# A change to a kernel

A Trainium2 kernel in Tile. Each change is traced through the code before it is run; then its result is given, and at the end why.

## The inputs

From the reference program:

~~~python
D_MODEL = 2048
BATCH = 1
SEQ = 512
DEPTH = 1
N_MIXERS = 2
GRID_W = 64
NA_HEADS = 16
NA_HEAD_DIM = D_MODEL // NA_HEADS
WIN_H = 8
WIN_W = 16
ML_PROJ_FACTOR = 2
ML_INNER = ML_PROJ_FACTOR * D_MODEL
ML_HEADS = 4
ML_HEAD_DIM = ML_INNER // ML_HEADS
ML_QKV_BLOCK = 4
ML_CONV_K = 4
ML_CHUNK = 64
MLP_HIDDEN = 4 * D_MODEL
RMS_EPS = 1e-6
LN_EPS = 1e-5
kernel_name = 'hybrid_natten_mlstm_encoder'
_drawn_inputs = setup_inputs
def setup_inputs(seed: int = 0) -> dict:
    key = jax.random.key(seed)
    ks = iter(jax.random.split(key, 32))
    nrm = lambda shape, s: jax.random.normal(next(ks), shape, jnp.float32) * s
    n_a = (DEPTH + N_MIXERS - 1) // N_MIXERS
    n_m = DEPTH // N_MIXERS
    D, I, NH = D_MODEL, ML_INNER, ML_HEADS
    f_bias = jnp.tile(jnp.linspace(3.0, 6.0, NH, dtype=jnp.float32), 2)
    return {
        'x': nrm((BATCH, SEQ, D), 1.0),
        'norm_mix': 1.0 + nrm((DEPTH, D), 0.02),
        'norm_mlp': 1.0 + nrm((DEPTH, D), 0.02),
        'na_w_qkv': nrm((n_a, D, 3 * D), D ** -0.5),
        'na_q_gain': 1.0 + nrm((n_a, NA_HEAD_DIM), 0.02),
        'na_k_gain': 1.0 + nrm((n_a, NA_HEAD_DIM), 0.02),
        'na_rel_bias': nrm((n_a, NA_HEADS, 2 * WIN_H - 1, 2 * WIN_W - 1), 0.1),
        'na_w_o': nrm((n_a, D, D), D ** -0.5),
        'ml_w_up': nrm((n_m, D, 2 * I), D ** -0.5),
        'ml_conv_w': nrm((n_m, ML_CONV_K, I), ML_CONV_K ** -0.5),
        'ml_conv_b': nrm((n_m, I), 0.02),
        'ml_w_q': nrm((n_m, I // ML_QKV_BLOCK, ML_QKV_BLOCK, ML_QKV_BLOCK), ML_QKV_BLOCK ** -0.5),
        'ml_w_k': nrm((n_m, I // ML_QKV_BLOCK, ML_QKV_BLOCK, ML_QKV_BLOCK), ML_QKV_BLOCK ** -0.5),
        'ml_w_v': nrm((n_m, I // ML_QKV_BLOCK, ML_QKV_BLOCK, ML_QKV_BLOCK), ML_QKV_BLOCK ** -0.5),
        'ml_w_ig': nrm((n_m, 3 * I, 2 * NH), (3 * I) ** -0.5),
        'ml_b_ig': nrm((n_m, 2 * NH), 0.1),
        'ml_w_fg': nrm((n_m, 3 * I, 2 * NH), (3 * I) ** -0.5),
        'ml_b_fg': f_bias[None, :] + nrm((n_m, 2 * NH), 0.1),
        'ml_out_norm': 1.0 + nrm((n_m, I), 0.02),
        'ml_skip': 1.0 + nrm((n_m, I), 0.02),
        'ml_w_down': nrm((n_m, I, D), I ** -0.5),
        'mlp_w1': nrm((DEPTH, D, MLP_HIDDEN), D ** -0.5),
        'mlp_w2': nrm((DEPTH, MLP_HIDDEN, D), MLP_HIDDEN ** -0.5),
    }
def setup_inputs(seed=0):
    import zlib
    import numpy as np
    out = dict(_drawn_inputs(seed))
    spreads = {}
    factors = {'norm_mix': 8.0,
     'norm_mlp': 8.889,
     'na_q_gain': 8.0,
     'na_k_gain': 8.0,
     'na_rel_bias': 3.809}
    for name, (base, spread) in spreads.items():
        noise = np.random.default_rng([zlib.crc32(name.encode()), seed]).standard_normal(out[name].shape)
        drawn = base * np.exp(spread * noise) if base else spread * noise
        out[name] = __import__('jax').numpy.asarray(drawn.astype(out[name].dtype))
    for name, factor in factors.items():
        out[name] = (out[name] * factor).astype(out[name].dtype)
    return out
~~~

## The kernel

This version passes the check below.

~~~python
from contextlib import ExitStack
import numpy as np
import concourse.bass as bass
import concourse.tile as tile
from concourse import mybir
from concourse.masks import make_identity
from concourse._compat import with_exitstack
F32 = mybir.dt.float32
F32R = mybir.dt.float32r
AF = mybir.ActivationFunctionType
ALU = mybir.AluOpType
AX = mybir.AxisListType
P = 128
T = 512
D = 2048
KT = D // P
ROWS, COLS = 8, 64
HEADS = 16
WIN_W = 16
HID = 8192
NCH = HID // D
QB = 4
CPB = COLS // QB
KW = 256
KSTART = (0, 64, 192, 256)
BOFF = (16, 8, 8, 0)
VOFF = (0, 128, 64, 192, 320, 256, 384)
VTILE = ((0, 1), (2, 3), (3, 4), (5, 6))
BW = 48 * ROWS
EPS = 1e-6
SCALE = float(P) ** -0.5
NEG = -3.0e38
def window_masks():
    m = np.full((QB, P, KW), NEG, np.float32)
    for b in range(QB):
        for cl in range(CPB):
            c = b * CPB + cl
            c0 = min(max(c - WIN_W // 2, 0), COLS - WIN_W)
            k0 = c0 - KSTART[b] // ROWS
            m[b, cl * ROWS:(cl + 1) * ROWS, k0 * ROWS:(k0 + WIN_W) * ROWS] = 0.0
    return m
@with_exitstack
def natten_mlp_kernel(ctx, tc, x, norm_mix, norm_mlp, w_qkv, q_gain, k_gain, bias, masks, w_o, w1, w2, out):
    nc = tc.nc
    const = ctx.enter_context(tc.tile_pool(name="const", bufs=1))
    act = ctx.enter_context(tc.tile_pool(name="act", bufs=16))
    res = ctx.enter_context(tc.tile_pool(name="res", bufs=16))
    work = ctx.enter_context(tc.tile_pool(name="work", bufs=32))
    raw = ctx.enter_context(tc.tile_pool(name="raw", bufs=2))
    hl = ctx.enter_context(tc.tile_pool(name="hl", bufs=4))
    small = ctx.enter_context(tc.tile_pool(name="small", bufs=4))
    pmm = ctx.enter_context(tc.tile_pool(name="pmm", bufs=3, space=bass.MemoryType.PSUM))
    pat = ctx.enter_context(tc.tile_pool(name="pat", bufs=5, space=bass.MemoryType.PSUM))
    def wtile(name, dt=F32):
        return work.tile([P, T], dt, tag="w", name=name)
    def bank(name):
        return pat.tile([P, T], F32, tag="b", name=name)
    ident = const.tile([P, P], F32, name="ident")
    make_identity(nc, ident)
    ones = const.tile([P, P], F32, name="ones")
    nc.vector.memset(ones, 1.0 / P)
    ones_r = const.tile([P, P], F32R, name="ones_r")
    nc.vector.tensor_copy(out=ones_r, in_=ones)
    onesd = const.tile([P, P], F32, name="onesd")
    nc.vector.memset(onesd, 1.0 / D)
    onesd_r = const.tile([P, P], F32R, name="onesd_r")
    nc.vector.tensor_copy(out=onesd_r, in_=onesd)
    eps = const.tile([P, 1], F32, name="eps")
    nc.vector.memset(eps, EPS)
    g_mix = const.tile([P, KT], F32, name="g_mix")
    g_mlp = const.tile([P, KT], F32, name="g_mlp")
    g_q = const.tile([P, 1], F32, name="g_q")
    g_k = const.tile([P, 1], F32, name="g_k")
    for dst, src in ((g_mix, norm_mix), (g_mlp, norm_mlp), (g_q, q_gain), (g_k, k_gain)):
        nc.gpsimd.dma_start(out=dst, in_=src.rearrange("(k p) -> p k", p=P))
    x_v = x.rearrange("(r j c) d -> j c r d", r=ROWS, j=QB)
    out_v = out.rearrange("(r j c) d -> j c r d", r=ROWS, j=QB)
    def load_x(n):
        t = raw.tile([P, QB, T], F32, tag="raw", name=f"x_{n}")
        for j in range(QB):
            nc.scalar.dma_start(out=t[:, j, :], in_=x_v[j, :, :, n * T:(n + 1) * T])
        return t
    def transposed(src, cols, name):
        ps = bank(name)
        for j in range(QB):
            nc.tensor.transpose(out=ps[:, j * P:(j + 1) * P], in_=src[:, j, cols], identity=ident)
        return ps
    def split(src, name):
        h = wtile(f"{name}h", F32R)
        l = wtile(f"{name}l", F32R)
        nc.scalar.activation(h, src, AF.Copy)
        nc.vector.tensor_tensor(out=l, in0=src, in1=h.bitcast(F32), op=ALU.subtract)
        return h, l
    def load_w(src, name):
        t = raw.tile([P, KT, P], F32, tag="raw", name=f"w_{name}")
        nc.sync.dma_start(out=t, in_=src.rearrange("(k p) n -> p k n", p=P))
        parts = []
        for i in range(4):
            h = hl.tile([P, 4, P], F32R, tag="wh", name=f"wh_{name}_{i}")
            l = hl.tile([P, 4, P], F32R, tag="wl", name=f"wl_{name}_{i}")
            s = t[:, 4 * i:4 * i + 4, :]
            nc.scalar.activation(h, s, AF.Copy)
            nc.vector.tensor_tensor(out=l, in0=s, in1=h.bitcast(F32), op=ALU.subtract)
            parts.append((h, l))
        return parts
    def product(src, a, name):
        w = load_w(src, name)
        ps = pmm.tile([P, T], F32, tag="mm", name=f"mm_{name}")
        for k in range(KT):
            h, l = w[k // 4]
            ah, al = a[k]
            nc.tensor.matmul(out=ps, lhsT=h[:, k % 4, :], rhs=ah, start=(k == 0), stop=False)
            nc.tensor.matmul(out=ps, lhsT=h[:, k % 4, :], rhs=al, start=False, stop=False)
            nc.tensor.matmul(out=ps, lhsT=l[:, k % 4, :], rhs=ah, start=False, stop=(k == KT - 1))
        return ps
    def rsqrt_mean(sq, ones_t, name, pool_out=None):
        sh, sl = split(sq, f"sq_{name}")
        ms = bank(f"ms_{name}")
        nc.tensor.matmul(out=ms, lhsT=ones_t, rhs=sh, start=True, stop=False)
        nc.tensor.matmul(out=ms, lhsT=ones_t, rhs=sl, start=False, stop=True)
        ln = wtile(f"ln_{name}")
        nc.scalar.activation(ln, ms, AF.Ln, bias=eps)
        y = wtile(f"y_{name}")
        nc.scalar.activation(y, ln, AF.Exp, scale=-0.5)
        u = wtile(f"u_{name}")
        nc.vector.scalar_tensor_tensor(out=u, in0=y, scalar=-0.5, in1=y, op0=ALU.mult, op1=ALU.mult)
        v = wtile(f"v_{name}")
        nc.vector.scalar_tensor_tensor(out=v, in0=ms, scalar=eps, in1=u, op0=ALU.add, op1=ALU.mult)
        r = pool_out if pool_out is not None else wtile(f"r_{name}")
        nc.vector.scalar_tensor_tensor(out=r, in0=v, scalar=1.5, in1=y, op0=ALU.add, op1=ALU.mult)
        return r
    xa = []
    sqa = const.tile([P, T], F32, name="sqa")
    for n in range(4):
        t = load_x(n)
        for m in range(4):
            k = 4 * n + m
            ps = transposed(t, slice(m * P, (m + 1) * P), f"xt_{k}")
            h = act.tile([P, T], F32R, tag="h", name=f"xh_{k}")
            l = act.tile([P, T], F32R, tag="l", name=f"xl_{k}")
            nc.scalar.activation(h, ps, AF.Copy, scale=g_mix[:, k:k + 1])
            nc.vector.scalar_tensor_tensor(out=l, in0=ps, scalar=g_mix[:, k:k + 1], in1=h.bitcast(F32),
                                           op0=ALU.mult, op1=ALU.subtract)
            if k == 0:
                nc.scalar.activation(sqa, ps, AF.Square)
            else:
                sq = wtile(f"xsq_{k}")
                nc.scalar.activation(sq, ps, AF.Square)
                nc.gpsimd.tensor_tensor(out=sqa, in0=sqa, in1=sq, op=ALU.add)
            xa.append((h, l))
    rstd = const.tile([P, T], F32, name="rstd")
    rsqrt_mean(sqa, onesd_r, "x", rstd)
    mask = [wtile(f"mask_{i}") for i in range(2)]
    for i in range(2):
        nc.gpsimd.dma_start(out=mask[i].rearrange("p (b k) -> p b k", b=2),
                            in_=masks[2 * i:2 * i + 2].rearrange("b p k -> p b k"))
    def qk_head(h, off, gain, name):
        ps = product(w_qkv[:, off + h * P:off + (h + 1) * P], xa, f"{name}{h}")
        q = wtile(f"{name}_{h}")
        nc.vector.tensor_tensor(out=q, in0=ps, in1=rstd, op=ALU.mult)
        sq = wtile(f"{name}s_{h}")
        nc.scalar.activation(sq, q, AF.Square)
        r = rsqrt_mean(sq, ones_r, f"{name}{h}")
        qn = wtile(f"{name}n_{h}")
        nc.vector.scalar_tensor_tensor(out=qn, in0=q, scalar=gain, in1=r, op0=ALU.mult, op1=ALU.mult)
        return split(qn, f"{name}n_{h}")
    def v_head(h):
        ps = product(w_qkv[:, 2 * D + h * P:2 * D + (h + 1) * P], xa, f"v{h}")
        vt = wtile(f"vt_{h}")
        nc.vector.tensor_tensor(out=vt, in0=ps, in1=rstd, op=ALU.mult)
        parts = []
        for g in range(2):
            offs = VOFF[4 * g:4 * g + 4]
            n = len(offs) * P
            pv = bank(f"pv_{h}_{g}")
            for i, o in enumerate(offs):
                nc.tensor.transpose(out=pv[:, i * P:(i + 1) * P], in_=vt[:, o:o + P], identity=ident)
            vh = wtile(f"vh_{h}_{g}", F32R)
            vl = wtile(f"vl_{h}_{g}", F32R)
            nc.scalar.activation(vh[:, :n], pv[:, :n], AF.Copy)
            nc.vector.tensor_tensor(out=vl[:, :n], in0=pv[:, :n], in1=vh[:, :n].bitcast(F32), op=ALU.subtract)
            parts.append((vh, vl))
        return parts
    def attend(h, q, k, v):
        bt = wtile(f"bt_{h}")
        nc.gpsimd.dma_start(out=bt[:, :BW], in_=bias[h])
        o = bank(f"o_{h}")
        for pr in range(2):
            bm = wtile(f"bm_{h}_{pr}")
            for i in range(2):
                b = 2 * pr + i
                nc.vector.tensor_tensor(out=bm[:, i * KW:(i + 1) * KW], in0=mask[pr][:, i * KW:(i + 1) * KW],
                                        in1=bt[:, BOFF[b] * ROWS:BOFF[b] * ROWS + KW], op=ALU.add)
            s = bank(f"s_{h}_{pr}")
            for i in range(2):
                b = 2 * pr + i
                qs, ks, os = slice(b * P, (b + 1) * P), slice(KSTART[b], KSTART[b] + KW), slice(i * KW, (i + 1) * KW)
                nc.tensor.matmul(out=s[:, os], lhsT=q[0][:, qs], rhs=k[0][:, ks], start=True, stop=False)
                nc.tensor.matmul(out=s[:, os], lhsT=q[0][:, qs], rhs=k[1][:, ks], start=False, stop=False)
                nc.tensor.matmul(out=s[:, os], lhsT=q[1][:, qs], rhs=k[0][:, ks], start=False, stop=True)
            t = wtile(f"t_{h}_{pr}")
            nc.vector.scalar_tensor_tensor(out=t, in0=s, scalar=SCALE, in1=bm, op0=ALU.mult, op1=ALU.add)
            nm = small.tile([P, 2], F32, tag="nm", name=f"nm_{h}_{pr}")
            nc.vector.tensor_reduce(out=nm, in_=t.rearrange("p (b k) -> p b k", b=2), axis=AX.X, op=ALU.max, negate=True)
            sm = small.tile([P, 2], F32, tag="sm", name=f"sm_{h}_{pr}")
            e = wtile(f"e_{h}_{pr}")
            for i in range(2):
                nc.scalar.activation(e[:, i * KW:(i + 1) * KW], t[:, i * KW:(i + 1) * KW], AF.Exp,
                                     bias=nm[:, i:i + 1], accum_out=sm[:, i:i + 1])
            rs = small.tile([P, 2], F32, tag="rs", name=f"rs_{h}_{pr}")
            nc.vector.reciprocal(out=rs, in_=sm)
            p = wtile(f"p_{h}_{pr}")
            for i in range(2):
                nc.vector.tensor_scalar(out=p[:, i * KW:(i + 1) * KW], in0=e[:, i * KW:(i + 1) * KW],
                                        scalar1=rs[:, i:i + 1], scalar2=None, op0=ALU.mult)
            pt = bank(f"pt_{h}_{pr}")
            for i in range(4):
                nc.tensor.transpose(out=pt[:, i * P:(i + 1) * P], in_=p[:, i * P:(i + 1) * P], identity=ident)
            ph = wtile(f"ph_{h}_{pr}", F32R)
            pl = wtile(f"pl_{h}_{pr}", F32R)
            nc.scalar.activation(ph, pt, AF.Copy)
            nc.vector.tensor_tensor(out=pl, in0=pt, in1=ph.bitcast(F32), op=ALU.subtract)
            for i in range(2):
                b = 2 * pr + i
                qs = slice(b * P, (b + 1) * P)
                for n in range(2):
                    vi = VTILE[b][n]
                    vh, vl = (z[:, (vi % 4) * P:(vi % 4 + 1) * P] for z in v[vi // 4])
                    ks = slice((2 * i + n) * P, (2 * i + n + 1) * P)
                    nc.tensor.matmul(out=o[:, qs], lhsT=vh, rhs=ph[:, ks], start=(n == 0), stop=False)
                    nc.tensor.matmul(out=o[:, qs], lhsT=vh, rhs=pl[:, ks], start=False, stop=False)
                    nc.tensor.matmul(out=o[:, qs], lhsT=vl, rhs=ph[:, ks], start=False, stop=(n == 1))
        r = res.tile([P, T], F32, tag="r", name=f"at_{h}")
        nc.scalar.activation(r, o, AF.Copy)
        return r
    heads = []
    for h in range(HEADS):
        q = qk_head(h, 0, g_q, "q")
        k = qk_head(h, D, g_k, "k")
        v = v_head(h)
        heads.append(attend(h, q, k, v))
    oa = [split(heads[h], f"oa_{h}") for h in range(HEADS)]
    xb = []
    acc = []
    for f in range(KT):
        if f % 4 == 0:
            xr = load_x(f // 4)
        ps = product(w_o[:, f * P:(f + 1) * P], oa, f"o{f}")
        px = transposed(xr, slice((f % 4) * P, (f % 4 + 1) * P), f"xr_{f}")
        xt = small.tile([P, T], F32, tag="xt", name=f"xr_{f}", bufs=1)
        nc.scalar.activation(xt, px, AF.Copy)
        a = res.tile([P, T], F32, tag="r", name=f"acc_{f}")
        nc.vector.tensor_tensor(out=a, in0=ps, in1=xt, op=ALU.add)
        if f == 0:
            nc.scalar.activation(sqa, a, AF.Square)
        else:
            sq = small.tile([P, T], F32, tag="xt", name=f"asq_{f}", bufs=1)
            nc.scalar.activation(sq, a, AF.Square)
            nc.gpsimd.tensor_tensor(out=sqa, in0=sqa, in1=sq, op=ALU.add)
        h = act.tile([P, T], F32R, tag="h", name=f"ah_{f}")
        l = act.tile([P, T], F32R, tag="l", name=f"al_{f}")
        nc.scalar.activation(h, a, AF.Copy, scale=g_mlp[:, f:f + 1])
        nc.vector.scalar_tensor_tensor(out=l, in0=a, scalar=g_mlp[:, f:f + 1], in1=h.bitcast(F32),
                                       op0=ALU.mult, op1=ALU.subtract)
        xb.append((h, l))
        acc.append(a)
    rstd2 = const.tile([P, T], F32, name="rstd2")
    for c in range(NCH):
        ha = []
        for n in range(KT):
            col = (c * KT + n) * P
            ps = product(w1[:, col:col + P], xb, f"h{c}_{n}")
            if c == 0 and n == 0:
                rsqrt_mean(sqa, onesd_r, "a", rstd2)
            z = small.tile([P, T], F32, tag="z", name=f"z_{c}_{n}", bufs=2)
            nc.vector.scalar_tensor_tensor(out=z, in0=ps, scalar=0.0, in1=rstd2, op0=ALU.max, op1=ALU.mult)
            nc.scalar.activation(z, z, AF.Square)
            ha.append(split(z, f"ha_{c}_{n}"))
        for f in range(KT):
            ps = product(w2[c * D:(c + 1) * D, f * P:(f + 1) * P], ha, f"y{c}_{f}")
            nc.vector.tensor_tensor(out=acc[f], in0=acc[f], in1=ps, op=ALU.add)
            if c == NCH - 1:
                py = bank(f"py_{f}")
                for j in range(QB):
                    nc.tensor.transpose(out=py[:, j * P:(j + 1) * P], in_=acc[f][:, j * P:(j + 1) * P], identity=ident)
                y = small.tile([P, QB, P], F32, tag="z", name=f"yo_{f}", bufs=2)
                nc.scalar.activation(y.rearrange("p j d -> p (j d)"), py, AF.Copy)
                for j in range(QB):
                    nc.scalar.dma_start(out=out_v[j, :, :, f * P:(f + 1) * P], in_=y[:, j, :])
def kernel(**inputs):
    import concourse.bacc as bacc
    from concourse.bass_utils import run_bass_kernel_spmd
    a = {k: np.asarray(v) for k, v in inputs.items()}
    rb = a["na_rel_bias"][0]
    wide = np.zeros((HEADS, rb.shape[1], 63), np.float32)
    wide[:, :, 16:47] = rb
    cl = np.arange(CPB)[:, None, None, None]
    r = np.arange(ROWS)[None, :, None, None]
    u = np.arange(48)[None, None, :, None]
    i = np.arange(ROWS)[None, None, None, :]
    bias = wide[:, i - r + 7 + 0 * u + 0 * cl, u - cl + 15 + 0 * r + 0 * i].reshape(HEADS, P, BW)
    ins = {
        "x": a["x"].reshape(T, D),
        "norm_mix": a["norm_mix"].reshape(D),
        "norm_mlp": a["norm_mlp"].reshape(D),
        "w_qkv": a["na_w_qkv"][0],
        "q_gain": a["na_q_gain"].reshape(P),
        "k_gain": a["na_k_gain"].reshape(P),
        "bias": bias,
        "masks": window_masks(),
        "w_o": a["na_w_o"][0],
        "w1": a["mlp_w1"][0],
        "w2": a["mlp_w2"][0],
    }
    nc = bacc.Bacc("TRN2", target_bir_lowering=False, num_devices=1)
    arrays, args = {}, []
    for name, v in ins.items():
        v = np.ascontiguousarray(v)
        arrays[f"in_{name}"] = v
        args.append(nc.dram_tensor(f"in_{name}", v.shape, mybir.dt.from_np(v.dtype), kind="ExternalInput").ap())
    out = nc.dram_tensor("out_0", (T, D), F32, kind="ExternalOutput").ap()
    with tile.TileContext(nc) as tc:
        natten_mlp_kernel(tc, *args, out)
    res = run_bass_kernel_spmd(nc, [arrays], core_ids=[0])
    return res.results[0]["out_0"].reshape(a["x"].shape)
~~~

## The check

Each version is built for the chip and then run in the instruction-level simulator with its race detector on. The run must end, and the outputs must be finite and agree with the reference within bounds. A version can fail by a data race, a semaphore race, a deadlock, NaN or inf, wrong values, a read of memory that it has not written, or a refusal by the build. The simulator fills memory that was never written with NaN and refuses most reads of bytes that still belong to an earlier tile. Tile gives a tile its slot at its first write; tiles of one tag take their slots in the order in which the code first writes them, while other ready work may be reordered; a deadlock over slots is found when the kernel is built.

## Change 1, to the kernel above

~~~diff
--- before.py
+++ after.py
@@ -21,32 +21,33 @@
 NCH = HID // D
 QB = 4
 CPB = COLS // QB
-KW = 256
-KSTART = (0, 64, 192, 256)
-BOFF = (16, 8, 8, 0)
-VOFF = (0, 128, 64, 192, 320, 256, 384)
-VTILE = ((0, 1), (2, 3), (3, 4), (5, 6))
+NPC = 4
+KTP = KT // NPC
 BW = 48 * ROWS
 EPS = 1e-6
 SCALE = float(P) ** -0.5
 NEG = -3.0e38
 def window_masks():
-    m = np.full((QB, P, KW), NEG, np.float32)
-    for b in range(QB):
+    def mask(block, first, width):
+        m = np.full((P, width * ROWS), NEG, np.float32)
         for cl in range(CPB):
-            c = b * CPB + cl
-            c0 = min(max(c - WIN_W // 2, 0), COLS - WIN_W)
-            k0 = c0 - KSTART[b] // ROWS
-            m[b, cl * ROWS:(cl + 1) * ROWS, k0 * ROWS:(k0 + WIN_W) * ROWS] = 0.0
-    return m
+            c0 = min(max(block * CPB + cl - WIN_W // 2, 0), COLS - WIN_W) - first
+            m[cl * ROWS:(cl + 1) * ROWS, c0 * ROWS:(c0 + WIN_W) * ROWS] = 0.0
+        return m
+    return np.concatenate([mask(0, 0, 32), mask(3, 32, 32)], axis=1), mask(1, 0, 48)
+class Unit:
+    def __init__(self, name, src, act, done, early=False):
+        self.name, self.src, self.act, self.done, self.early = name, src, act, done, early
+        self.raw, self.parts, self.ps, self.piece = {}, {}, None, None
 @with_exitstack
-def natten_mlp_kernel(ctx, tc, x, norm_mix, norm_mlp, w_qkv, q_gain, k_gain, bias, masks, w_o, w1, w2, out):
+def natten_mlp_kernel(ctx, tc, x, norm_mix, norm_mlp, w_qkv, q_gain, k_gain, bias, mask_ends, mask_inner,
+                      w_o, w1, w2, out):
     nc = tc.nc
     const = ctx.enter_context(tc.tile_pool(name="const", bufs=1))
-    act = ctx.enter_context(tc.tile_pool(name="act", bufs=16))
-    res = ctx.enter_context(tc.tile_pool(name="res", bufs=16))
+    act = ctx.enter_context(tc.tile_pool(name="act", bufs=KT))
+    res = ctx.enter_context(tc.tile_pool(name="res", bufs=KT))
     work = ctx.enter_context(tc.tile_pool(name="work", bufs=32))
-    raw = ctx.enter_context(tc.tile_pool(name="raw", bufs=2))
+    raw = ctx.enter_context(tc.tile_pool(name="raw", bufs=5))
     hl = ctx.enter_context(tc.tile_pool(name="hl", bufs=4))
     small = ctx.enter_context(tc.tile_pool(name="small", bufs=4))
     pmm = ctx.enter_context(tc.tile_pool(name="pmm", bufs=3, space=bass.MemoryType.PSUM))
@@ -55,238 +56,327 @@
         return work.tile([P, T], dt, tag="w", name=name)
     def bank(name):
         return pat.tile([P, T], F32, tag="b", name=name)
+    def ttile(name):
+        return small.tile([P, T], F32, tag="t", name=name, bufs=1)
+    nc.scalar.preload_act_table_set("natural_log_exp_and_others")
     ident = const.tile([P, P], F32, name="ident")
     make_identity(nc, ident)
-    ones = const.tile([P, P], F32, name="ones")
-    nc.vector.memset(ones, 1.0 / P)
-    ones_r = const.tile([P, P], F32R, name="ones_r")
-    nc.vector.tensor_copy(out=ones_r, in_=ones)
-    onesd = const.tile([P, P], F32, name="onesd")
-    nc.vector.memset(onesd, 1.0 / D)
-    onesd_r = const.tile([P, P], F32R, name="onesd_r")
-    nc.vector.tensor_copy(out=onesd_r, in_=onesd)
+    ones_r = {}
+    for n in (P, D):
+        tmp = ttile(f"ones_{n}")
+        nc.vector.memset(tmp[:, :P], 1.0 / n)
+        ones_r[n] = const.tile([P, P], F32R, name=f"ones_r_{n}")
+        nc.vector.tensor_copy(out=ones_r[n], in_=tmp[:, :P])
     eps = const.tile([P, 1], F32, name="eps")
     nc.vector.memset(eps, EPS)
     g_mix = const.tile([P, KT], F32, name="g_mix")
     g_mlp = const.tile([P, KT], F32, name="g_mlp")
     g_q = const.tile([P, 1], F32, name="g_q")
     g_k = const.tile([P, 1], F32, name="g_k")
-    for dst, src in ((g_mix, norm_mix), (g_mlp, norm_mlp), (g_q, q_gain), (g_k, k_gain)):
+    for dst, src in ((g_mix, norm_mix), (g_q, q_gain), (g_k, k_gain), (g_mlp, norm_mlp)):
         nc.gpsimd.dma_start(out=dst, in_=src.rearrange("(k p) -> p k", p=P))
     x_v = x.rearrange("(r j c) d -> j c r d", r=ROWS, j=QB)
     out_v = out.rearrange("(r j c) d -> j c r d", r=ROWS, j=QB)
-    def load_x(n):
-        t = raw.tile([P, QB, T], F32, tag="raw", name=f"x_{n}")
-        for j in range(QB):
-            nc.scalar.dma_start(out=t[:, j, :], in_=x_v[j, :, :, n * T:(n + 1) * T])
-        return t
-    def transposed(src, cols, name):
+    def transposed(srcs, name):
         ps = bank(name)
-        for j in range(QB):
-            nc.tensor.transpose(out=ps[:, j * P:(j + 1) * P], in_=src[:, j, cols], identity=ident)
+        for j, s in enumerate(srcs):
+            nc.tensor.transpose(out=ps[:, j * P:(j + 1) * P], in_=s, identity=ident)
         return ps
-    def split(src, name):
-        h = wtile(f"{name}h", F32R)
-        l = wtile(f"{name}l", F32R)
+    def pair(in_act, name):
+        if in_act:
+            return (act.tile([P, T], F32R, tag="h", name=f"{name}h"), act.tile([P, T], F32R, tag="l", name=f"{name}l"))
+        return wtile(f"{name}h", F32R), wtile(f"{name}l", F32R)
+    def split(src, name, in_act=False):
+        h, l = pair(in_act, name)
         nc.scalar.activation(h, src, AF.Copy)
         nc.vector.tensor_tensor(out=l, in0=src, in1=h.bitcast(F32), op=ALU.subtract)
         return h, l
-    def load_w(src, name):
-        t = raw.tile([P, KT, P], F32, tag="raw", name=f"w_{name}")
-        nc.sync.dma_start(out=t, in_=src.rearrange("(k p) n -> p k n", p=P))
-        parts = []
-        for i in range(4):
-            h = hl.tile([P, 4, P], F32R, tag="wh", name=f"wh_{name}_{i}")
-            l = hl.tile([P, 4, P], F32R, tag="wl", name=f"wl_{name}_{i}")
-            s = t[:, 4 * i:4 * i + 4, :]
-            nc.scalar.activation(h, s, AF.Copy)
-            nc.vector.tensor_tensor(out=l, in0=s, in1=h.bitcast(F32), op=ALU.subtract)
-            parts.append((h, l))
-        return parts
-    def product(src, a, name):
-        w = load_w(src, name)
-        ps = pmm.tile([P, T], F32, tag="mm", name=f"mm_{name}")
-        for k in range(KT):
-            h, l = w[k // 4]
-            ah, al = a[k]
-            nc.tensor.matmul(out=ps, lhsT=h[:, k % 4, :], rhs=ah, start=(k == 0), stop=False)
-            nc.tensor.matmul(out=ps, lhsT=h[:, k % 4, :], rhs=al, start=False, stop=False)
-            nc.tensor.matmul(out=ps, lhsT=l[:, k % 4, :], rhs=ah, start=False, stop=(k == KT - 1))
-        return ps
-    def rsqrt_mean(sq, ones_t, name, pool_out=None):
+    def split_gain(src, gain, name, in_act=False):
+        h, l = pair(in_act, name)
+        nc.scalar.activation(h, src, AF.Copy, scale=gain)
+        nc.vector.scalar_tensor_tensor(out=l, in0=src, scalar=gain, in1=h.bitcast(F32),
+                                       op0=ALU.mult, op1=ALU.subtract)
+        return h, l
+    side = []
+    pos = [0]
+    def later(lag, fn):
+        side.append((pos[0] + lag, fn))
+    def run_side(until):
+        while True:
+            due = sorted((s for s in side if s[0] <= until), key=lambda s: s[0])
+            if not due:
+                return
+            for s in due:
+                side.remove(s)
+                s[1]()
+    def load_raw(u, i):
+        if u.early:
+            t = work.tile([P, KTP, P], F32, tag="w", name=f"w_{u.name}_{i}")
+            nc.sync.dma_start(out=t, in_=u.src[i * KTP * P:(i + 1) * KTP * P].rearrange("(k p) n -> p k n", p=P))
+            u.raw[i] = t
+        elif i % 2 == 0:
+            t = raw.tile([P, 2 * KTP, P], F32, tag="raw", name=f"w_{u.name}_{i}")
+            nc.sync.dma_start(out=t, in_=u.src[i * KTP * P:(i + 2) * KTP * P].rearrange("(k p) n -> p k n", p=P))
+            u.raw[i], u.raw[i + 1] = t[:, :KTP], t[:, KTP:]
+    def split_raw(u, i):
+        h = hl.tile([P, KTP, P], F32R, tag="wh", name=f"wh_{u.name}_{i}")
+        l = hl.tile([P, KTP, P], F32R, tag="wl", name=f"wl_{u.name}_{i}")
+        s = u.raw.pop(i)
+        nc.scalar.activation(h, s, AF.Copy)
+        nc.vector.tensor_tensor(out=l, in0=s, in1=h.bitcast(F32), op=ALU.subtract)
+        u.parts[i] = (h, l)
+    def multiply(u, i):
+        if u.ps is None:
+            u.ps = pmm.tile([P, T], F32, tag="mm", name=f"mm_{u.name}")
+        h, l = u.parts.pop(i)
+        for kk in range(KTP):
+            k = i * KTP + kk
+            ah, al = u.act[k]
+            nc.tensor.matmul(out=u.ps, lhsT=h[:, kk, :], rhs=ah, start=(k == 0), stop=False)
+            nc.tensor.matmul(out=u.ps, lhsT=h[:, kk, :], rhs=al, start=False, stop=False)
+            nc.tensor.matmul(out=u.ps, lhsT=l[:, kk, :], rhs=ah, start=False, stop=(k == KT - 1))
+    def run(chunks):
+        AHEAD, LOAD = 3, 10
+        loaded = prepared = 0
+        for n, (u, i, before) in enumerate(chunks):
+            if before is not None:
+                before()
+            while loaded < min(n + LOAD + 1, len(chunks)):
+                load_raw(*chunks[loaded][:2])
+                loaded += 1
+            while prepared < min(n + AHEAD + 1, len(chunks)):
+                split_raw(*chunks[prepared][:2])
+                prepared += 1
+            multiply(u, i)
+            pos[0] += 1
+            if u.piece is not None:
+                u.piece(i)
+            if i == NPC - 1:
+                u.done(u.ps)
+            run_side(pos[0])
+    def rsqrt_mean(sq, n, name, r, then, lag=2):
         sh, sl = split(sq, f"sq_{name}")
-        ms = bank(f"ms_{name}")
-        nc.tensor.matmul(out=ms, lhsT=ones_t, rhs=sh, start=True, stop=False)
-        nc.tensor.matmul(out=ms, lhsT=ones_t, rhs=sl, start=False, stop=True)
-        ln = wtile(f"ln_{name}")
-        nc.scalar.activation(ln, ms, AF.Ln, bias=eps)
-        y = wtile(f"y_{name}")
-        nc.scalar.activation(y, ln, AF.Exp, scale=-0.5)
-        u = wtile(f"u_{name}")
-        nc.vector.scalar_tensor_tensor(out=u, in0=y, scalar=-0.5, in1=y, op0=ALU.mult, op1=ALU.mult)
-        v = wtile(f"v_{name}")
-        nc.vector.scalar_tensor_tensor(out=v, in0=ms, scalar=eps, in1=u, op0=ALU.add, op1=ALU.mult)
-        r = pool_out if pool_out is not None else wtile(f"r_{name}")
-        nc.vector.scalar_tensor_tensor(out=r, in0=v, scalar=1.5, in1=y, op0=ALU.add, op1=ALU.mult)
-        return r
+        def sums():
+            ms = bank(f"ms_{name}")
+            nc.tensor.matmul(out=ms, lhsT=ones_r[n], rhs=sh, start=True, stop=False)
+            nc.tensor.matmul(out=ms, lhsT=ones_r[n], rhs=sl, start=False, stop=True)
+            y = wtile(f"y_{name}")
+            nc.scalar.activation(y, ms, AF.Ln, bias=eps)
+            nc.scalar.activation(y, y, AF.Exp, scale=-0.5)
+            nc.vector.scalar_tensor_tensor(out=r, in0=y, scalar=-0.5, in1=y, op0=ALU.mult, op1=ALU.mult)
+            nc.vector.scalar_tensor_tensor(out=r, in0=ms, scalar=eps, in1=r, op0=ALU.add, op1=ALU.mult)
+            nc.vector.scalar_tensor_tensor(out=r, in0=r, scalar=1.5, in1=y, op0=ALU.add, op1=ALU.mult)
+            if then is not None:
+                then()
+        later(lag, sums)
     xa = []
     sqa = const.tile([P, T], F32, name="sqa")
-    for n in range(4):
-        t = load_x(n)
-        for m in range(4):
-            k = 4 * n + m
-            ps = transposed(t, slice(m * P, (m + 1) * P), f"xt_{k}")
-            h = act.tile([P, T], F32R, tag="h", name=f"xh_{k}")
-            l = act.tile([P, T], F32R, tag="l", name=f"xl_{k}")
-            nc.scalar.activation(h, ps, AF.Copy, scale=g_mix[:, k:k + 1])
-            nc.vector.scalar_tensor_tensor(out=l, in0=ps, scalar=g_mix[:, k:k + 1], in1=h.bitcast(F32),
-                                           op0=ALU.mult, op1=ALU.subtract)
-            if k == 0:
-                nc.scalar.activation(sqa, ps, AF.Square)
-            else:
-                sq = wtile(f"xsq_{k}")
-                nc.scalar.activation(sq, ps, AF.Square)
-                nc.gpsimd.tensor_tensor(out=sqa, in0=sqa, in1=sq, op=ALU.add)
-            xa.append((h, l))
-    rstd = const.tile([P, T], F32, name="rstd")
-    rsqrt_mean(sqa, onesd_r, "x", rstd)
-    mask = [wtile(f"mask_{i}") for i in range(2)]
-    for i in range(2):
-        nc.gpsimd.dma_start(out=mask[i].rearrange("p (b k) -> p b k", b=2),
-                            in_=masks[2 * i:2 * i + 2].rearrange("b p k -> p b k"))
-    def qk_head(h, off, gain, name):
-        ps = product(w_qkv[:, off + h * P:off + (h + 1) * P], xa, f"{name}{h}")
-        q = wtile(f"{name}_{h}")
-        nc.vector.tensor_tensor(out=q, in0=ps, in1=rstd, op=ALU.mult)
-        sq = wtile(f"{name}s_{h}")
-        nc.scalar.activation(sq, q, AF.Square)
-        r = rsqrt_mean(sq, ones_r, f"{name}{h}")
-        qn = wtile(f"{name}n_{h}")
-        nc.vector.scalar_tensor_tensor(out=qn, in0=q, scalar=gain, in1=r, op0=ALU.mult, op1=ALU.mult)
-        return split(qn, f"{name}n_{h}")
-    def v_head(h):
-        ps = product(w_qkv[:, 2 * D + h * P:2 * D + (h + 1) * P], xa, f"v{h}")
-        vt = wtile(f"vt_{h}")
-        nc.vector.tensor_tensor(out=vt, in0=ps, in1=rstd, op=ALU.mult)
-        parts = []
-        for g in range(2):
-            offs = VOFF[4 * g:4 * g + 4]
-            n = len(offs) * P
-            pv = bank(f"pv_{h}_{g}")
-            for i, o in enumerate(offs):
-                nc.tensor.transpose(out=pv[:, i * P:(i + 1) * P], in_=vt[:, o:o + P], identity=ident)
-            vh = wtile(f"vh_{h}_{g}", F32R)
-            vl = wtile(f"vl_{h}_{g}", F32R)
-            nc.scalar.activation(vh[:, :n], pv[:, :n], AF.Copy)
-            nc.vector.tensor_tensor(out=vl[:, :n], in0=pv[:, :n], in1=vh[:, :n].bitcast(F32), op=ALU.subtract)
-            parts.append((vh, vl))
-        return parts
-    def attend(h, q, k, v):
-        bt = wtile(f"bt_{h}")
-        nc.gpsimd.dma_start(out=bt[:, :BW], in_=bias[h])
-        o = bank(f"o_{h}")
-        for pr in range(2):
-            bm = wtile(f"bm_{h}_{pr}")
-            for i in range(2):
-                b = 2 * pr + i
-                nc.vector.tensor_tensor(out=bm[:, i * KW:(i + 1) * KW], in0=mask[pr][:, i * KW:(i + 1) * KW],
-                                        in1=bt[:, BOFF[b] * ROWS:BOFF[b] * ROWS + KW], op=ALU.add)
-            s = bank(f"s_{h}_{pr}")
-            for i in range(2):
-                b = 2 * pr + i
-                qs, ks, os = slice(b * P, (b + 1) * P), slice(KSTART[b], KSTART[b] + KW), slice(i * KW, (i + 1) * KW)
-                nc.tensor.matmul(out=s[:, os], lhsT=q[0][:, qs], rhs=k[0][:, ks], start=True, stop=False)
-                nc.tensor.matmul(out=s[:, os], lhsT=q[0][:, qs], rhs=k[1][:, ks], start=False, stop=False)
-                nc.tensor.matmul(out=s[:, os], lhsT=q[1][:, qs], rhs=k[0][:, ks], start=False, stop=True)
-            t = wtile(f"t_{h}_{pr}")
-            nc.vector.scalar_tensor_tensor(out=t, in0=s, scalar=SCALE, in1=bm, op0=ALU.mult, op1=ALU.add)
-            nm = small.tile([P, 2], F32, tag="nm", name=f"nm_{h}_{pr}")
-            nc.vector.tensor_reduce(out=nm, in_=t.rearrange("p (b k) -> p b k", b=2), axis=AX.X, op=ALU.max, negate=True)
-            sm = small.tile([P, 2], F32, tag="sm", name=f"sm_{h}_{pr}")
-            e = wtile(f"e_{h}_{pr}")
-            for i in range(2):
-                nc.scalar.activation(e[:, i * KW:(i + 1) * KW], t[:, i * KW:(i + 1) * KW], AF.Exp,
-                                     bias=nm[:, i:i + 1], accum_out=sm[:, i:i + 1])
-            rs = small.tile([P, 2], F32, tag="rs", name=f"rs_{h}_{pr}")
-            nc.vector.reciprocal(out=rs, in_=sm)
-            p = wtile(f"p_{h}_{pr}")
-            for i in range(2):
-                nc.vector.tensor_scalar(out=p[:, i * KW:(i + 1) * KW], in0=e[:, i * KW:(i + 1) * KW],
-                                        scalar1=rs[:, i:i + 1], scalar2=None, op0=ALU.mult)
-            pt = bank(f"pt_{h}_{pr}")
-            for i in range(4):
-                nc.tensor.transpose(out=pt[:, i * P:(i + 1) * P], in_=p[:, i * P:(i + 1) * P], identity=ident)
-            ph = wtile(f"ph_{h}_{pr}", F32R)
-            pl = wtile(f"pl_{h}_{pr}", F32R)
-            nc.scalar.activation(ph, pt, AF.Copy)
-            nc.vector.tensor_tensor(out=pl, in0=pt, in1=ph.bitcast(F32), op=ALU.subtract)
-            for i in range(2):
-                b = 2 * pr + i
-                qs = slice(b * P, (b + 1) * P)
-                for n in range(2):
-                    vi = VTILE[b][n]
-                    vh, vl = (z[:, (vi % 4) * P:(vi % 4 + 1) * P] for z in v[vi // 4])
-                    ks = slice((2 * i + n) * P, (2 * i + n + 1) * P)
-                    nc.tensor.matmul(out=o[:, qs], lhsT=vh, rhs=ph[:, ks], start=(n == 0), stop=False)
-                    nc.tensor.matmul(out=o[:, qs], lhsT=vh, rhs=pl[:, ks], start=False, stop=False)
-                    nc.tensor.matmul(out=o[:, qs], lhsT=vl, rhs=ph[:, ks], start=False, stop=(n == 1))
-        r = res.tile([P, T], F32, tag="r", name=f"at_{h}")
-        nc.scalar.activation(r, o, AF.Copy)
-        return r
-    heads = []
+    rstd = const.tile([P, T], F32, tag="rstd", name="rstd")
+    def add_squares(k, src, sq):
+        nc.scalar.activation(sqa if k == 0 else sq, src, AF.Square)
+        if k:
+            nc.gpsimd.tensor_tensor(out=sqa, in0=sqa, in1=sq, op=ALU.add)
+    xt = {}
+    def load_x(n):
+        for j in range(QB):
+            xt[n, j] = wtile(f"x_{n}_{j}")
+            nc.scalar.dma_start(out=xt[n, j], in_=x_v[j, :, :, n * T:(n + 1) * T])
+    def enter_x(n):
+        def go():
+            for m in range(KTP):
+                k = n * KTP + m
+                ps = transposed([xt[n, j][:, m * P:(m + 1) * P] for j in range(QB)], f"xt_{k}")
+                xa.append(split_gain(ps, g_mix[:, k:k + 1], f"x{k}", in_act=True))
+                add_squares(k, ps, wtile(f"xsq_{k}") if k else None)
+            if n == 3:
+                rsqrt_mean(sqa, D, "x", rstd, None)
+        return go
+    masks = [wtile("mask_ends"), wtile("mask_inner")]
+    bts = {}
+    def load_bias(h):
+        if h < HEADS:
+            bts[h] = wtile(f"bt_{h}")
+            nc.gpsimd.dma_start(out=bts[h][:, :BW], in_=bias[h])
+    oa = [None] * HEADS
+    class Head:
+        def __init__(self, h):
+            self.h = h
+        def qk_done(self, which, gain):
+            def done(ps):
+                name = f"{which}{self.h}"
+                q = wtile(f"{name}r")
+                nc.vector.tensor_tensor(out=q, in0=ps, in1=rstd, op=ALU.mult)
+                sq = wtile(f"{name}s")
+                nc.scalar.activation(sq, q, AF.Square)
+                r = wtile(f"{name}n")
+                def then():
+                    nc.vector.scalar_tensor_tensor(out=r, in0=q, scalar=gain, in1=r, op0=ALU.mult, op1=ALU.mult)
+                    setattr(self, which, split(r, name))
+                rsqrt_mean(sq, P, name, r, then)
+            return done
+        def v_done(self, ps):
+            h = self.h
+            self.vt = wtile(f"vt_{h}")
+            nc.vector.tensor_tensor(out=self.vt, in0=ps, in1=rstd, op=ALU.mult)
+            self.bm = [wtile(f"bm_{h}_{i}") for i in range(2)]
+            bt = bts.pop(h)
+            me, mi = masks
+            nc.vector.tensor_tensor(out=self.bm[0][:, :256], in0=me[:, :256], in1=bt[:, 128:384], op=ALU.add)
+            nc.vector.tensor_tensor(out=self.bm[0][:, 256:], in0=me[:, 256:], in1=bt[:, 0:256], op=ALU.add)
+            nc.vector.tensor_tensor(out=self.bm[1][:, :BW], in0=mi[:, :BW], in1=bt[:, :BW], op=ALU.add)
+            load_bias(h + 1)
+            self.p = {}
+            later(1, self.values)
+            later(1, lambda: self.scores(0, ((0, 0, 256, 0), (3, 256, 256, 256))))
+            later(2, lambda: self.scores(1, ((1, 0, 384, 0),)))
+            later(3, lambda: self.scores(2, ((2, 128, 384, 0),)))
+            later(6, self.probabilities)
+            later(8, self.mix)
+        def values(self):
+            pv = transposed([self.vt[:, j * P:(j + 1) * P] for j in range(QB)], f"pv_{self.h}")
+            self.v = split(pv, f"v{self.h}")
+        def scores(self, n, blocks):
+            h, width = self.h, sum(w for _, _, w, _ in blocks)
+            s = bank(f"s_{h}_{n}")
+            for b, k0, w, o in blocks:
+                q, k = ([z[:, b * P:(b + 1) * P] for z in self.q], [z[:, k0:k0 + w] for z in self.k])
+                nc.tensor.matmul(out=s[:, o:o + w], lhsT=q[0], rhs=k[0], start=True, stop=False)
+                nc.tensor.matmul(out=s[:, o:o + w], lhsT=q[0], rhs=k[1], start=False, stop=False)
+                nc.tensor.matmul(out=s[:, o:o + w], lhsT=q[1], rhs=k[0], start=False, stop=True)
+            m = len(blocks)
+            t = wtile(f"t_{h}_{n}")
+            nc.vector.scalar_tensor_tensor(out=t[:, :width], in0=s[:, :width], scalar=SCALE,
+                                           in1=self.bm[min(n, 1)][:, :width], op0=ALU.mult, op1=ALU.add)
+            st = small.tile([P, 6], F32, tag="st", name=f"st_{h}_{n}", bufs=8)
+            nc.vector.tensor_reduce(out=st[:, 0:m], in_=t[:, :width].rearrange("p (b k) -> p b k", b=m),
+                                    axis=AX.X, op=ALU.max, negate=True)
+            for i, (_, _, w, o) in enumerate(blocks):
+                nc.scalar.activation(t[:, o:o + w], t[:, o:o + w], AF.Exp, bias=st[:, i:i + 1],
+                                     accum_out=st[:, 2 + i:3 + i])
+            nc.vector.reciprocal(out=st[:, 4:4 + m], in_=st[:, 2:2 + m])
+            for i, (b, _, w, o) in enumerate(blocks):
+                nc.vector.tensor_scalar(out=t[:, o:o + w], in0=t[:, o:o + w], scalar1=st[:, 4 + i:5 + i],
+                                        scalar2=None, op0=ALU.mult)
+                self.p[b] = t[:, o:o + w]
+        def probabilities(self):
+            h, p = self.h, self.p
+            tiles = ((1, (0, 1, 2)), (2, (1, 2, 3)), (0, (0, 1)), (3, (2, 3)))
+            first = (0, 0, 1, 2)
+            self.pt = []
+            ps = None
+            for n, blocks in tiles:
+                if n != 3:
+                    ps, o = bank(f"pt_{h}_{n}"), 0
+                o0 = o
+                for b in blocks:
+                    k = (n - first[b]) * P
+                    nc.tensor.transpose(out=ps[:, o:o + P], in_=p[b][:, k:k + P], identity=ident)
+                    o += P
+                self.pt.append((n, blocks[0] * P, o0, o))
+                if n != 0:
+                    ph = wtile(f"ph_{h}_{n}", F32R)
+                    pl = wtile(f"pl_{h}_{n}", F32R)
+                    nc.scalar.activation(ph[:, :o], ps[:, :o], AF.Copy)
+                    nc.vector.tensor_tensor(out=pl[:, :o], in0=ps[:, :o], in1=ph[:, :o].bitcast(F32), op=ALU.subtract)
+                    if n == 3:
+                        self.pt[2] += (ph, pl)
+                    self.pt[-1] += (ph, pl)
+        def mix(self):
+            h = self.h
+            o = bank(f"o_{h}")
+            vh, vl = self.v
+            for i, (n, q0, o0, o1, ph, pl) in enumerate(self.pt):
+                dst = o[:, q0:q0 + o1 - o0]
+                vs = slice(n * P, (n + 1) * P)
+                last = i == len(self.pt) - 1
+                nc.tensor.matmul(out=dst, lhsT=vh[:, vs], rhs=ph[:, o0:o1], start=(i == 0), stop=False, skip_group_check=True)
+                nc.tensor.matmul(out=dst, lhsT=vh[:, vs], rhs=pl[:, o0:o1], start=False, stop=False, skip_group_check=True)
+                nc.tensor.matmul(out=dst, lhsT=vl[:, vs], rhs=ph[:, o0:o1], start=False, stop=last, skip_group_check=True)
+            r = res.tile([P, T], F32, tag="r", name=f"at_{h}")
+            nc.scalar.activation(r, o, AF.Copy)
+            heads_out.append(r)
+            if h == HEADS - 1:
+                enter_heads(h, HEADS)
+    heads_out = []
+    def enter_heads(h0, h1):
+        for h in range(h0, h1):
+            oa[h] = split(heads_out[h], f"oa_{h}", in_act=True)
+    head_units = []
     for h in range(HEADS):
-        q = qk_head(h, 0, g_q, "q")
-        k = qk_head(h, D, g_k, "k")
-        v = v_head(h)
-        heads.append(attend(h, q, k, v))
-    oa = [split(heads[h], f"oa_{h}") for h in range(HEADS)]
-    xb = []
-    acc = []
-    for f in range(KT):
-        if f % 4 == 0:
-            xr = load_x(f // 4)
-        ps = product(w_o[:, f * P:(f + 1) * P], oa, f"o{f}")
-        px = transposed(xr, slice((f % 4) * P, (f % 4 + 1) * P), f"xr_{f}")
-        xt = small.tile([P, T], F32, tag="xt", name=f"xr_{f}", bufs=1)
-        nc.scalar.activation(xt, px, AF.Copy)
-        a = res.tile([P, T], F32, tag="r", name=f"acc_{f}")
-        nc.vector.tensor_tensor(out=a, in0=ps, in1=xt, op=ALU.add)
-        if f == 0:
-            nc.scalar.activation(sqa, a, AF.Square)
-        else:
-            sq = small.tile([P, T], F32, tag="xt", name=f"asq_{f}", bufs=1)
-            nc.scalar.activation(sq, a, AF.Square)
-            nc.gpsimd.tensor_tensor(out=sqa, in0=sqa, in1=sq, op=ALU.add)
-        h = act.tile([P, T], F32R, tag="h", name=f"ah_{f}")
-        l = act.tile([P, T], F32R, tag="l", name=f"al_{f}")
-        nc.scalar.activation(h, a, AF.Copy, scale=g_mlp[:, f:f + 1])
-        nc.vector.scalar_tensor_tensor(out=l, in0=a, scalar=g_mlp[:, f:f + 1], in1=h.bitcast(F32),
-                                       op0=ALU.mult, op1=ALU.subtract)
-        xb.append((h, l))
-        acc.append(a)
-    rstd2 = const.tile([P, T], F32, name="rstd2")
+        hd = Head(h)
+        early = h == 0
+        head_units.append([
+            Unit(f"q{h}", w_qkv[:, h * P:(h + 1) * P], xa, hd.qk_done("q", g_q), early),
+            Unit(f"k{h}", w_qkv[:, D + h * P:D + (h + 1) * P], xa, hd.qk_done("k", g_k), early),
+            Unit(f"v{h}", w_qkv[:, 2 * D + h * P:2 * D + (h + 1) * P], xa, hd.v_done, early),
+        ])
+    head_units[-1][2].piece = lambda i: enter_heads(i * KTP, min((i + 1) * KTP, HEADS - 1))
+    xb, acc, xr = [], [], {}
+    def o_done(f):
+        def done(ps):
+            px = transposed([xr[f][:, j * P:(j + 1) * P] for j in range(QB)], f"px_{f}")
+            t = ttile(f"xt_{f}")
+            nc.scalar.activation(t, px, AF.Copy)
+            a = res.tile([P, T], F32, tag="r", name=f"acc_{f}")
+            nc.vector.tensor_tensor(out=a, in0=ps, in1=t, op=ALU.add)
+            xb.append(split_gain(a, g_mlp[:, f:f + 1], f"a{f}"))
+            add_squares(f, a, ttile(f"asq_{f}") if f else None)
+            acc.append(a)
+            if f == KT - 1:
+                rsqrt_mean(sqa, D, "a", rstd2, None, lag=3)
+        return done
+    rstd2 = rstd
+    def load_xr(f):
+        def go():
+            xr[f] = raw.tile([P, T], F32, tag="xr", name=f"xr_{f}", bufs=1)
+            for j in range(QB):
+                nc.sync.dma_start(out=xr[f][:, j * P:(j + 1) * P], in_=x_v[j, :, :, f * P:(f + 1) * P])
+        return go
+    o_units = [Unit(f"o{f}", w_o[:, f * P:(f + 1) * P], oa, o_done(f)) for f in range(KT)]
+    ha = {}
+    def h_done(c, n):
+        def done(ps):
+            z = ttile(f"z_{c}_{n}")
+            nc.vector.scalar_tensor_tensor(out=z, in0=ps, scalar=0.0, in1=rstd2, op0=ALU.max, op1=ALU.mult)
+            nc.scalar.activation(z, z, AF.Square)
+            ha[c].append(split(z, f"ha_{c}_{n}", in_act=True))
+        return done
+    def y_done(c, f):
+        def done(ps):
+            nc.vector.tensor_tensor(out=acc[f], in0=acc[f], in1=ps, op=ALU.add)
+            if c < NCH - 1:
+                return
+            py = transposed([acc[f][:, j * P:(j + 1) * P] for j in range(QB)], f"py_{f}")
+            y = ttile(f"y_{f}")
+            nc.scalar.activation(y, py, AF.Copy)
+            for j in range(QB):
+                nc.scalar.dma_start(out=out_v[j, :, :, f * P:(f + 1) * P], in_=y[:, j * P:(j + 1) * P])
+        return done
+    mlp_units = []
     for c in range(NCH):
-        ha = []
+        ha[c] = []
         for n in range(KT):
             col = (c * KT + n) * P
-            ps = product(w1[:, col:col + P], xb, f"h{c}_{n}")
-            if c == 0 and n == 0:
-                rsqrt_mean(sqa, onesd_r, "a", rstd2)
-            z = small.tile([P, T], F32, tag="z", name=f"z_{c}_{n}", bufs=2)
-            nc.vector.scalar_tensor_tensor(out=z, in0=ps, scalar=0.0, in1=rstd2, op0=ALU.max, op1=ALU.mult)
-            nc.scalar.activation(z, z, AF.Square)
-            ha.append(split(z, f"ha_{c}_{n}"))
+            mlp_units.append(Unit(f"h{c}_{n}", w1[:, col:col + P], xb, h_done(c, n)))
         for f in range(KT):
-            ps = product(w2[c * D:(c + 1) * D, f * P:(f + 1) * P], ha, f"y{c}_{f}")
-            nc.vector.tensor_tensor(out=acc[f], in0=acc[f], in1=ps, op=ALU.add)
-            if c == NCH - 1:
-                py = bank(f"py_{f}")
-                for j in range(QB):
-                    nc.tensor.transpose(out=py[:, j * P:(j + 1) * P], in_=acc[f][:, j * P:(j + 1) * P], identity=ident)
-                y = small.tile([P, QB, P], F32, tag="z", name=f"yo_{f}", bufs=2)
-                nc.scalar.activation(y.rearrange("p j d -> p (j d)"), py, AF.Copy)
-                for j in range(QB):
-                    nc.scalar.dma_start(out=out_v[j, :, :, f * P:(f + 1) * P], in_=y[:, j, :])
+            mlp_units.append(Unit(f"y{c}_{f}", w2[c * D:(c + 1) * D, f * P:(f + 1) * P], ha[c], y_done(c, f)))
+    for n in range(4):
+        load_x(n)
+    chunks = []
+    for i in range(NPC):
+        for n, u in enumerate(head_units[0]):
+            chunks.append((u, i, enter_x(i) if n == 0 else None))
+    for us in head_units[1:]:
+        chunks += [(u, i, None) for u in us for i in range(NPC)]
+    chunks += [(u, i, None) for u in o_units[:3] for i in range(NPC - 1)]
+    for f, u in enumerate(o_units):
+        chunks += [(u, i, load_xr(f) if i == NPC - 1 else None) for i in range(NPC - 1 if f < 3 else 0, NPC)]
+    chunks += [(u, i, None) for u in mlp_units for i in range(NPC)]
+    nc.gpsimd.dma_start(out=masks[0], in_=mask_ends)
+    nc.gpsimd.dma_start(out=masks[1][:, :BW], in_=mask_inner)
+    load_bias(0)
+    run(chunks)
+    run_side(1 << 30)
 def kernel(**inputs):
     import concourse.bacc as bacc
     from concourse.bass_utils import run_bass_kernel_spmd
@@ -299,6 +389,7 @@
     u = np.arange(48)[None, None, :, None]
     i = np.arange(ROWS)[None, None, None, :]
     bias = wide[:, i - r + 7 + 0 * u + 0 * cl, u - cl + 15 + 0 * r + 0 * i].reshape(HEADS, P, BW)
+    mask_ends, mask_inner = window_masks()
     ins = {
         "x": a["x"].reshape(T, D),
         "norm_mix": a["norm_mix"].reshape(D),
@@ -307,7 +398,8 @@
         "q_gain": a["na_q_gain"].reshape(P),
         "k_gain": a["na_k_gain"].reshape(P),
         "bias": bias,
-        "masks": window_masks(),
+        "mask_ends": mask_ends,
+        "mask_inner": mask_inner,
         "w_o": a["na_w_o"][0],
         "w1": a["mlp_w1"][0],
         "w2": a["mlp_w2"][0],
~~~

### Trace

1. Hunks in order.
- Constants: `KW`, `KSTART`, `BOFF`, `VOFF`, `VTILE` go; `NPC=4`, `KTP=4` come. Masks become `mask_ends` [128,512] and `mask_inner` [128,384].
- Pools: `raw` goes to 5 slots of [P,8,P] plus tag `xr`. `small` gets tags `t` and `st`. `work` stays at 32 slots of tag `w`.
- `pair`, `split`, `split_gain`: the pair goes to `act` (tags `h`, `l`) only with `in_act=True`, otherwise to `work`.
- `later`, `run_side`, `run`: weights move in 4-k-tile chunks, and side work is traced at a later `pos`.
- `rsqrt_mean`: the split is immediate, `sums` is deferred, and `r` is updated in place.
- `Head`: new key ranges, `st` columns, banks `s`, `pt`, `o`, and one accumulation group in `mix`.
- `oa` and `ha` move to `act`, `xb` moves to `work`, and `rstd2 = rstd`.
- Chunk list, and two host masks in place of one.

2. SBUF bytes per partition. `act` 65536, `res` 32768, `work` 65536, `raw` 20480+2048, `hl` 16384, `t` 2048, `st` 8×32=256. `const`: 1536 (ident and two ones), 224 (eps and gains, padded), 4096 (`sqa`, `rstd`). Total 210912, against about 208 KiB = 212992 usable (the Trainium skill, "SBUF — State Buffer"). The same sum for the passing version is 212064. PSUM is still 3+5 banks. It fits.

3. Does `work` hold out at the start? It holds 16 `x_n_j` tiles, 2 masks and `bt_0`, which is 19. `xsq_1..3` are freed after the GpSimd add. `LOAD=10` brings 11 early weight tiles, making 30. Each weight tile is freed by `split_raw`, and `x_0_*` is freed after the first transposes. The first of these releases (`xsq_1..3`, `x_0_*` and the first four weight tiles) wait on no further `w` slot.

4. Who writes `rstd` before its first read? Head 0's chunks are 0..11, and `pos` equals n on entry to chunk n.
- Chunk 9 is (q0, 3, `enter_x(3)`). `rsqrt_mean(sqa, D, "x", rstd, None)` queues `sums` at 9+2=11.
- In the same chunk `pos` becomes 10 and `u.done` traces `tensor_tensor(out=q, in0=ps, in1=rstd)`. `run_side(10)` finds nothing due.
- Chunk 10 (k0, 3): `pos` is 11, and `done` again reads `rstd` before `run_side(11)` writes it.
- v0 at `pos` 12 reads after the write.

So q0 and k0 read an unwritten tile. How the builder treats such a read is not printed; in the simulator it is a read of unwritten memory.

5. Are Python-side operands ready? For heads 1 to 15, k's `done` is at X+8, its `sums` at X+10 and `v_done` at X+12, so `self.k` exists for `scores` at X+13. For head 0, k's `sums` and `scores(0)` are both due at 13. The sort is stable and `sums` was appended first. Head 14's `mix` runs 8 chunks after v14, before v15's pieces. `oa[15]` appears 8 chunks after v15, and o0 piece 3 is the tenth chunk. All present in time.

6. Bias and mask indices. The host index `u - cl + 15` gives u = key column − 16b + 16. Block 0 from key column 0 starts at u=16, which is `bt[:, 128:384]`. Block 3 from 32, block 1 from 0 and block 2 from 16 all start at u=0. The inner window starts at 8+cl for block 1 and at 24+cl−16 for block 2, so one mask serves both. These agree.

7. `mix` uses `start=(i == 0)` only. Key tile 1 writes columns 0:384 after clearing the bank's bits. Tile 2 writes 128:512, adding on 128:384 and overwriting 384:512. Tiles 0 and 3 add on 0:256 and 256:512. The Trainium skill, "PSUM — Partial Sum Buffer", gives this idiom: the start flag goes only on the first matmul in the bank, and columns with clear bits are overwritten. In `scores(0)` the first group finishes before the second `start=True`, and only bits are cleared. The sums come out right.

8. `act` slots. After `multiply(v15, i)` the last readers of `xa[4i..4i+3]` are traced, and `enter_heads` then takes those slots. `ha[0]` follows o15, the last reader of `oa`; `ha[c+1]` follows `y{c}_15`. `pmm` holds o0, o1 and o2 open together, which is 3 of 3, with v15's bank already freed by `v_done`. `acc_0` needs a `res` slot, and all `at_h` are split by then. No cycle arises here.

9. `work` slots at the end of the output projection. `xb.append(split_gain(a, g_mlp[:, f:f + 1], f"a{f}"))` has no `in_act`, so each f takes two `w` tiles.
- f=0 holds 2, f=7 holds 16, f=15 holds 32, which is all of `bufs=32`.
- Their last readers are the matmuls of `h3_15`, through `Unit(f"h{c}_{n}", ..., xb, ...)`.
- Still in `o_done(15)`, `rsqrt_mean(sqa, D, "a", rstd2, None, lag=3)` calls `split(sq, "sq_a")` without `in_act`. That writes `sq_ah` and `sq_al`, and `sums` later writes `y_a`: 35 live tiles against 32 slots.
- Tiles of one tag are first written in code order, so `sq_ah` cannot precede `a15l`.

10. Can a slot come free? `sums` is due at R+3 and `h0_0`'s `done` is at R+4, so `scalar_tensor_tensor(out=z, in0=ps, ..., in1=rstd2)` depends on the rewrite of `rstd`. The chain is:
- `sq_ah` needs a `w` slot.
- A slot needs an `xb` tile to be released, which needs `h3_15`'s matmuls.
- Those need a `pmm` bank, and `h0_0..h0_2` hold all three until their `z` is written.
- `z_0_0` needs `rstd2`, which needs `sq_ah`.

The passing code kept `xb` in `act` and computed `rstd2` after `oa` had left `work`. Here the cycle is closed on every schedule.

11. The remainder. `xr` (1 slot) is loaded before piece 3 of each o unit and read in that unit's `done`. Tag `t` (1 slot) goes `xt_f`, `asq_f`, `z`, `y` in sequence, each read before the next is written. `add_squares` gives GpSimd only SBUF operands. `st` columns 0:m, 2:2+m and 4:4+m are each written before they are read.

12. Weighing. There are two certain faults: the unwritten `rstd` read by q0 and k0 (step 4), and the slot cycle on tag `w` (steps 9 and 10). The first would show in the simulator. A deadlock over slots is found when the kernel is built, so it comes earlier. The forecast is a deadlock reported at build time, at the allocation of `sq_ah`.

Verdict before the run: it deadlocks (chance of passing: 2 in 100).

### Result

The version deadlocked.

~~~text
DeadlockException: Deadlock detected!
Tile sq_ah_7467 (needed by I-7469, InstActivation from kernel.py::91) is waiting for a slot of tag 'w' of pool 'work' (bufs=32); all of that tag's slots are held by a0h_6216, a0l_6217, a10h_7010, a10l_7011, a11h_7100, a11l_7101, a12h_7190, a12l_7191, a13h_7280, a13l_7281, a14h_7370, a14l_7371, a15h_7460, a15l_7461, a1h_6253, a1l_6254, a2h_6290, a2l_6291, a3h_6380, a3l_6381, a4h_6470, a4l_6471, a5h_6560, a5l_6561, a6h_6650, a6l_6651, a7h_6740, a7l_6741, a8h_6830, a8l_6831, a9h_6920, a9l_6921.
Tile mm_h0_3_7714 (needed by I-7715, InstMatmult from kernel.py::135) is waiting for a slot of tag 'mm' of pool 'pmm' (bufs=3); all of that tag's slots are held by mm_h0_0_7477, mm_h0_1_7562, mm_h0_2_7638.
Tile wh_h0_4_0_7727 (needed by I-7729, InstActivation from kernel.py::125) is waiting for a slot of tag 'wh' of pool 'hl' (bufs=4); all of that tag's slots are held by wh_h0_3_0_7651, wh_h0_3_1_7669, wh_h0_3_2_7685, wh_h0_3_3_7710.
Tile w_h0_6_2_7784 (needed by I-7785, InstDMACopy from kernel.py::119) is waiting for a slot of tag 'raw' of pool 'raw' (bufs=5); all of that tag's slots are held by w_h0_4_0_7591, w_h0_4_2_7632, w_h0_5_0_7667, w_h0_5_2_7708, w_h0_6_0_7743.
If the tiles on a line above must be live at the same time, raise bufs= for their tag or give some of them another tag.
  line 414, in kernel: with tile.TileContext(nc) as tc:
~~~

## Trying a fix

Steps 9 and 10 found it: sq_ah_7467 wants tag 'w' (bufs=32), held by a0h_6216 through a15l_7461, while mm_h0_0_7477 to mm_h0_2_7638 hold 'mm'. The rsqrt temporaries need other tags; step 4's early reads of rstd need mending too.

~~~diff
--- before.py
+++ after.py
@@ -155,11 +155,11 @@
                 u.done(u.ps)
             run_side(pos[0])
-    def rsqrt_mean(sq, n, name, r, then, lag=2):
-        sh, sl = split(sq, f"sq_{name}")
+    def rsqrt_mean(sq, n, name, r, then, lag=2, in_act=False):
+        sh, sl = split(sq, f"sq_{name}", in_act)
         def sums():
             ms = bank(f"ms_{name}")
             nc.tensor.matmul(out=ms, lhsT=ones_r[n], rhs=sh, start=True, stop=False)
             nc.tensor.matmul(out=ms, lhsT=ones_r[n], rhs=sl, start=False, stop=True)
-            y = wtile(f"y_{name}")
+            y = ttile(f"y_{name}") if in_act else wtile(f"y_{name}")
             nc.scalar.activation(y, ms, AF.Ln, bias=eps)
             nc.scalar.activation(y, y, AF.Exp, scale=-0.5)
@@ -169,5 +169,8 @@
             if then is not None:
                 then()
-        later(lag, sums)
+        if lag:
+            later(lag, sums)
+        else:
+            sums()
     xa = []
     sqa = const.tile([P, T], F32, name="sqa")
@@ -190,5 +193,5 @@
                 add_squares(k, ps, wtile(f"xsq_{k}") if k else None)
             if n == 3:
-                rsqrt_mean(sqa, D, "x", rstd, None)
+                rsqrt_mean(sqa, D, "x", rstd, None, lag=0)
         return go
     masks = [wtile("mask_ends"), wtile("mask_inner")]
@@ -324,5 +327,5 @@
             acc.append(a)
             if f == KT - 1:
-                rsqrt_mean(sqa, D, "a", rstd2, None, lag=3)
+                rsqrt_mean(sqa, D, "a", rstd2, None, lag=3, in_act=True)
         return done
     rstd2 = rstd
~~~

After o15 the `oa` pairs leave `act`, so `sq_ah` and `sq_al` find slots there; `ha_0_15` may wait for them, but `sums` precedes `h0_0`'s `done`. `y_a` takes tag `t` between `asq_15` and `z_0_0`. With `lag=0`, `rstd` is written before q0 and k0 read it. No bytes are added. The message shows allocation reaching `a15l`; the untested remainder is the MLP's scheduling and all values, so a hidden fault remains possible. Chance of passing: 85 in 100.

The patched version passed the check.

The run confirms that both faults are gone for the check; the patched version was not run on a chip. The patch cures them: other tags for the `rsqrt_mean` temporaries end the slot cycle, and `sums` now precedes q0's `done` in the code. `lag=0` gives up the deferral that let the first `rstd` sums be traced two chunks later, behind pieces of q0 and k0. The two mends, four hunks in all, were tested only together.

## Why change 1 failed

The rule behind the message: tiles of one tag share `bufs` slots, and a slot returns only after its tile's last access, here its last reader. A tile that this reader depends on must therefore find a slot that is not held until that reader has run: a free one of the same tag, or one of another tag. Before the change, `xb` lived in `act`.

The second rule, from the check: a tile must be written before it is read. The original traced the whole of `rsqrt_mean` for `rstd` before any head's product.

On a chip. The build stops while the instructions are being ordered, so no program exists and nothing reaches a chip.

The trace in hindsight. Steps 9 and 10 decided it. One count in step 9 is too high: `y_a` is first written from `ms`, after the two matmuls that last read `sq_ah` and `sq_al`, so at most 34 `w` tiles must be live together, not 35; that still exceeds 32. Step 2 rested on assumed padding of the small tiles and on "about 208 KiB"; the patched version, with the same pools and `bufs`, settles that the space fits. Step 4's doubt about the unwritten `rstd` read is settled only this far: the build ended on the deadlock, and the read was never simulated. The patched version no longer contains it.

To carry over. When a change moves a long-lived set of tiles into a shared tag, count the set against `bufs`. Then check whether any tile written later under that tag is needed before the set's last reader can run.
